# A change to a kernel

A Trainium2 kernel in raw Bass. Each change is traced through the code before it is run; then its result is given, and at the end why.

## The inputs

From the reference program:

~~~python
D_MODEL = 1024
BATCH = 1
SEQ = 512
DEPTH = 1
DEC_BATCH = 8
DEC_SEQ = 4
PAST_LEN = 2048
PAGE_SIZE = 128
N_HEADS = 8
N_KV_HEADS = 2
HEAD_DIM = 64
GQA_GROUP = N_HEADS // N_KV_HEADS
D_ATTN = N_HEADS * HEAD_DIM
D_CONV = D_MODEL - D_ATTN
D_MIX = D_ATTN + D_CONV
D_KV = N_KV_HEADS * HEAD_DIM
D_IN = D_ATTN + 2 * D_KV + 3 * D_CONV
CONV_WIDTH = 3
WINDOW = 128
BLOCK = 128
N_META = 16
N_BUCKETS = 32
MAX_DISTANCE = 128
D_FF = 2816
DN_ALPHA = (2 * DEPTH) ** 0.25
DN_BETA = (8 * DEPTH) ** -0.25
LN_EPS = 1e-5
kernel_name = "hymba_swa_shortconv_macaron_deepnorm_step"
_drawn_inputs = setup_inputs
def setup_inputs(seed: int = 0) -> dict:
    key = jax.random.key(seed)
    ks = jax.random.split(key, 16)
    nrm = lambda k, shape: jax.random.normal(k, shape, jnp.float32)
    x_prompt = nrm(ks[0], (BATCH, SEQ, D_MODEL))
    x_sample = nrm(ks[1], (DEC_BATCH, DEC_SEQ, D_MODEL))
    cache_k = nrm(ks[2], (DEPTH, DEC_BATCH, WINDOW, N_KV_HEADS, HEAD_DIM))
    cache_v = nrm(ks[3], (DEPTH, DEC_BATCH, WINDOW, N_KV_HEADS, HEAD_DIM)) * DN_BETA
    state_conv = nrm(ks[4], (DEPTH, DEC_BATCH, CONV_WIDTH - 1, D_CONV)) * DN_BETA
    meta_tokens = nrm(ks[5], (N_META, D_MODEL))
    rel_bias = 0.5 * nrm(ks[6], (N_BUCKETS, N_HEADS))
    col_scale = jnp.concatenate([
        jnp.ones((D_ATTN + D_KV,), jnp.float32),
        jnp.full((D_KV,), DN_BETA, jnp.float32),
        jnp.ones((2 * D_CONV,), jnp.float32),
        jnp.full((D_CONV,), DN_BETA, jnp.float32)])
    w_in = nrm(ks[7], (DEPTH, D_MODEL, D_IN)) * (D_MODEL ** -0.5) * col_scale
    conv_w = nrm(ks[8], (DEPTH, CONV_WIDTH, D_CONV)) * (CONV_WIDTH ** -0.5)
    attn_sink = nrm(ks[9], (DEPTH, N_HEADS))
    w_out = nrm(ks[10], (DEPTH, D_MIX, D_MODEL)) * (D_MIX ** -0.5) * DN_BETA
    ffn_w_gate = nrm(ks[11], (DEPTH, 2, D_MODEL, D_FF)) * (D_MODEL ** -0.5)
    ffn_w_up = nrm(ks[12], (DEPTH, 2, D_MODEL, D_FF)) * (D_MODEL ** -0.5) * DN_BETA
    ffn_w_down = nrm(ks[13], (DEPTH, 2, D_FF, D_MODEL)) * (D_FF ** -0.5) * DN_BETA
    ln_g = 1.0 + 0.02 * nrm(ks[14], (DEPTH, 3, D_MODEL))
    ln_b = 0.02 * nrm(ks[15], (DEPTH, 3, D_MODEL))
    return {"x_prompt": x_prompt, "x_sample": x_sample, "cache_k": cache_k,
            "cache_v": cache_v, "state_conv": state_conv, "meta_tokens": meta_tokens,
            "rel_bias": rel_bias, "w_in": w_in, "conv_w": conv_w, "attn_sink": attn_sink,
            "w_out": w_out, "ffn_w_gate": ffn_w_gate, "ffn_w_up": ffn_w_up,
            "ffn_w_down": ffn_w_down, "ln_g": ln_g, "ln_b": ln_b}
def setup_inputs(seed=0):
    import zlib
    import numpy as np
    out = dict(_drawn_inputs(seed))
    spreads = {}
    factors = {'meta_tokens': 3.589, 'rel_bias': 3.87, 'attn_sink': 8.0}
    for name, (base, spread) in spreads.items():
        noise = np.random.default_rng([zlib.crc32(name.encode()), seed]).standard_normal(out[name].shape)
        drawn = base * np.exp(spread * noise) if base else spread * noise
        out[name] = __import__('jax').numpy.asarray(drawn.astype(out[name].dtype))
    for name, factor in factors.items():
        out[name] = (out[name] * factor).astype(out[name].dtype)
    return out
~~~

## The kernel

This version passes the check below. Parts that the changes do not touch are left out, as marked.

~~~python
from contextlib import ExitStack
import numpy as np
import concourse.bass as bass
from concourse import mybir
from concourse.alu_op_type import AluOpType as ALU
ACT = mybir.ActivationFunctionType
F32 = mybir.dt.float32
F32R = mybir.dt.float32r
AX_X = mybir.AxisListType.X
P = 128
D_MODEL = 1024
SEQ = 512
# ... lines 13 to 15 left out
N_HEADS = 8
N_KV = 2
GQA = N_HEADS // N_KV
HEAD_DIM = 64
D_ATTN = N_HEADS * HEAD_DIM
D_CONV = D_MODEL - D_ATTN
D_KV = N_KV * HEAD_DIM
WINDOW = 128
# ... lines 24 to 30 left out
PROMPT = N_META + SEQ
SAMPLE = DEC_BATCH * DEC_SEQ
TOK = PROMPT + SAMPLE
HALF = TOK // 2
KT = D_MODEL // P
FT = D_FF // P
CT = D_CONV // P
XT = 112
N_XT = TOK // XT
# ... lines 40 to 44 left out
N_PAIRS = FT // 2 - 1
A_PAIRS = 4
A_TILES = 2 + 2 * A_PAIRS
H_TILES = FT - A_TILES
K_UNITS = (((0, 4), (4, 8), (8, A_TILES)), ((0, 4), (4, 8), (8, H_TILES)))
# ... lines 50 to 55 left out
def plan_units():
    out = []
    for f in range(2):
        out += [("gu", f, u) for u in range(4)]
        for chunk, pairs in enumerate((range(A_PAIRS), range(A_PAIRS, N_PAIRS))):
# ... lines 61 to 83 left out
QMAX = 124
SPAN = QMAX + WINDOW
S_COLS = WINDOW + SAMPLE
T_W = WINDOW - 1 + SPAN + 1
# ... lines 88 to 107 left out
def plan_steps():
    free, done, t = {}, {}, 0
    for n, unit in enumerate(UNITS):
# ... lines 111 to 116 left out
        elif unit[0] == "st":
            t += 1
            free[n] = t
        elif unit[0] == "dn":
# ... lines 121 to 137 left out
        elif unit[0] == "wi":
# ... lines 139 to 146 left out
FREE, DONE, T_WI = plan_steps()
T_WO = T_WI + 2 * len(WI_ORDER)
T_GU = (0, T_WO + 2 * KT)
def plan_slots():
    ring, last, slot, before = list(range(RING)), {}, [], []
    for n, unit in enumerate(UNITS):
        if n < U_WI:
            at = n % RING
        elif n < U_GU[1] + 4:
# ... lines 156 to 163 left out
def following(n):
    for m in range(n + 1, U_END):
        if BEFORE[m] == n:
            return m if m < U_ENDS[UNITS[n][1]] or m in (U_WI, U_WI + 1) else None
    return None
def plan_loads():
    keys = []
    for n, unit in enumerate(UNITS):
        if unit[0] != "st":
            keys.append((n, ""))
        elif unit[3] == 0:
            keys += [(n, b) for b in ("11", "12", "21", "22")]
    first_fixed, end_fixed = keys.index((U_WI, "")), keys.index((U_GU[1] + 3, "")) + 1
    last, total, at, before, arrived = {}, [0] * RAWS, {}, {}, {}
    for i, (n, b) in enumerate(keys):
        if i < first_fixed:
            r = i % RAWS
        elif i < end_fixed:
# ... lines 182 to 185 left out
        before[n, b] = last.get(r)
# ... lines 187 to 213 left out
    return r_at("wo", L - 2 + c // KT, c % KT) if L in (2, 3) else r_at(L // 4, 1, c, L % 2)
def sum_count(L, c):
    if L >= 2:
        return (KT - 1) * L + c + 1
    return 2 * (L + 1) if c < 2 else 3 + c + L * (KT - 3)
R_FREE = 4
def bias_constants():
    d = 2 * WINDOW - 1 - np.arange(T_W)
    valid = (d >= 0) & (d <= WINDOW)
    exact = N_BUCKETS // 2
    df = np.maximum(d, 1).astype(np.float32)
    large = exact + (np.log(df / np.float32(exact)) / np.float32(np.log(MAX_DISTANCE / exact))
                     * np.float32(N_BUCKETS - exact)).astype(np.int32)
    bucket = np.where(d < exact, np.maximum(d, 0), np.minimum(large, N_BUCKETS - 1))
    one_hot = ((np.arange(N_BUCKETS)[:, None] == bucket[None, :]) & valid[None, :]).astype(np.float32)
    mask = np.broadcast_to(np.where(valid, 0.0, MASKED).astype(np.float32), (N_HEADS, T_W))
    return one_hot, np.ascontiguousarray(mask)
def build(nc, x_prompt, x_sample, cache_k, cache_v, state_conv, meta_tokens, rel_bias, w_in, conv_w,
          attn_sink, w_out, w_gate, w_up, w_down, ln_g, ln_b, identity, one_hot, mask_row,
          y_prompt, y_sample, new_k_prompt, new_v_prompt, new_conv_prompt,
          new_k_sample, new_v_sample, new_conv_sample):
    ctx = ExitStack()
    with ctx:
        def sb(name, shape, dt=F32, stack=ctx):
            return stack.enter_context(nc.sbuf_tensor(name, shape, dt))
        def sem(name):
            return ctx.enter_context(nc.semaphore(name))
        x_res = sb("x_res", [P, KT, TOK])
        w_raw = sb("w_raw", [P, SLOTS, KT * P])
        w_hi = sb("w_hi", [P, SLOTS, KT * P], F32R)
        sums = ExitStack()
        w_sum = sb("w_sum", [P, SLOTS, KT * P], F32, sums)
        sums.close()
        w_lo = sb("w_lo", [P, SLOTS, KT * P], F32R)
        ident = sb("ident", [P, P])
        mean_of = sb("mean_of", [P, P])
        coef = sb("coef", [P, 64])
        sinks = sb("sinks", [P, N_HEADS])
        sink_row = sb("sink_row", [P, 1])
        eps = sb("eps", [P, 1])
        ln_sum = sb("ln_sum", [P, 2, HALF])
        ln_sq = sb("ln_sq", [P, 2, HALF])
        rstd = sb("rstd", [P, HALF])
        warm = sb("warm", [P, 8])
        silu_g = sb("silu_g", [P, 2, HALF])
        h_f32 = sb("h_f32", [P, 2, HALF])
        ffn = ExitStack()
        x_hi = sb("x_hi", [P, KT, TOK], F32R, ffn)
        x_lo = sb("x_lo", [P, KT, TOK], F32R, ffn)
        t_hi = sb("t_hi", [P, 3, QT, HALF], F32R, ffn)
        t_lo = sb("t_lo", [P, 3, QT, HALF], F32R, ffn)
        ffn_h = ExitStack()
        h_hi = sb("h_hi", [P, H_TILES, TOK], F32R, ffn_h)
        h_lo = sb("h_lo", [P, H_TILES, TOK], F32R, ffn_h)
        more_raw = sb("more_raw", [P, RAWS - SLOTS, KT * P], F32, ffn_h)
        more_hi = sb("more_hi", [P, RING - SLOTS, KT * P], F32R, ffn_h)
        more_sums = ExitStack()
        more_sum = sb("more_sum", [P, RING - SLOTS, KT * P], F32, more_sums)
        more_sums.close()
        more_lo = sb("more_lo", [P, RING - SLOTS, KT * P], F32R, ffn_h)
        ffn_h.close()
# ... lines 275 to 281 stand in the diff
        bias_row = sb("bias_row", [N_HEADS, T_W], F32, early)
        early.close()
        combos = ExitStack()
        sb("pad_to_combos", [P, (H_TILES + 2) * TOK], F32, combos)
        t_raw = sb("t_raw", [P, 4, QT, HALF], F32, combos)
        combos.close()
        ffn.close()
        late = ExitStack()
        y_rows = sb("y_rows", [XT, 6, D_MODEL], F32, late)
        g_row = sb("g_row", [XT, D_MODEL], F32, late)
        b_row = sb("b_row", [XT, D_MODEL], F32, late)
        row_stats = sb("row_stats", [XT, 6, 3, 6], F32, late)
        row_mv = sb("row_mv", [XT, 6, 2], F32, late)
        row_std = sb("row_std", [XT, 6], F32, late)
        row_rstd = sb("row_rstd", [XT, 6], F32, late)
        row_shift = sb("row_shift", [XT, 6], F32, late)
        sb("pad_to_mix", [P, 2 * KT * TOK - 8 * D_MODEL - 6 * 23], F32, late)
        mix_hi = sb("mix_hi", [P, KT, TOK], F32R, late)
        mix_lo = sb("mix_lo", [P, KT, TOK], F32R, late)
        v_tok = sb("v_tok", [P, 13, P], F32, late)
        ut = ExitStack()
        u_rows = sb("u_rows", [DEC_BATCH, 3, D_CONV], F32, ut)
        ut.close()
        taps = sb("taps", [P, 3, HALF], F32, late)
        conv = sb("conv", [P, 2, 2, HALF], F32, late)
        cg_sb = sb("cg_sb", [P, 2, 2, HALF], F32, late)
        kc_t = sb("kc_t", [P, DEC_BATCH, P], F32, late)
        vc = sb("vc", [P, DEC_BATCH, P], F32, late)
        q_diag = sb("q_diag", [P, 2, P], F32, late)
        row_max = sb("row_max", [P, 3, GQA], F32, late)
        neg_max = sb("neg_max", [P, 3, GQA], F32, late)
        row_sum = sb("row_sum", [P, 3, GQA], F32, late)
        sink_exp = sb("sink_exp", [P, 3, GQA], F32, late)
        r_den = sb("r_den", [P, 3, GQA], F32, late)
        p_t = sb("p_t", [P, 2, GQA * QMAX], F32, late)
        kc = ExitStack()
        kc_rows = sb("kc_rows", [P, DEC_BATCH, P], F32, kc)
        st_rows = sb("st_rows", [DEC_BATCH * 2, D_CONV], F32, kc)
        kc.close()
        probs = sb("probs", [P, 3, GQA, SPAN], F32, late)
        q_t = sb("q_t", [P, GQA, TOK], F32, late)
        k_t = sb("k_t", [P, TOK], F32, late)
        v_t = sb("v_t", [P, TOK], F32, late)
        bias = sb("bias", [P, N_HEADS, SPAN], F32, late)
        bias_s = sb("bias_s", [P, 2, S_COLS], F32, late)
        u_p = sb("u_p", [P, CT, PROMPT + 2], F32, late)
        u_s = sb("u_s", [P, CT, DEC_BATCH, DEC_SEQ + 2], F32, late)
        late.close()
        banks = ctx.enter_context(nc.psum_tensor("banks", [P, 8, 512], F32))
        acc = [banks[:, i, :] for i in range(4)]
        aux = [banks[:, 4 + i, :] for i in range(4)]
        bias_dram = nc.dram_tensor("bias_dram", (N_HEADS, QMAX, T_W), F32, kind="Internal").ap()
        weights_in = [sem(f"weights_in{i}") for i in range(RAWS)]
        x_in = [sem(f"x_in{i}") for i in range(N_XT)]
        consts_in = sem("consts_in")
        bias_out = sem("bias_out")
        bias_in = sem("bias_in")
        bias_s_in = sem("bias_s_in")
        kc_in = sem("kc_in")
        vc_in = sem("vc_in")
        outputs_out = sem("outputs_out")
# ... lines 343 to 345 left out
        steps_done = sem("steps_done")
# ... lines 347 to 349 left out
        table_ready = sem("table_ready")
# ... lines 351 to 454 left out
        def pair_banks(j):
            x = 2 * ((j if j < A_PAIRS else j - A_PAIRS) % 2)
            return banks[:, x:x + 2, 0:HALF], banks[:, 4:6, 0:HALF], banks[:, 6:8, 0:HALF]
        h0_sb, h1_sb, c22_sb = (silu_g, h_f32), ln_sum, ln_sq
        def pair_tiles(j):
            i = 2 + 2 * j if j < A_PAIRS else 2 * (j - A_PAIRS)
# ... lines 461 to 524 left out
        def _(sp):
# ... lines 526 to 550 left out
            def load_constants():
                for dst, src in ((hot, one_hot), (bias_row, mask_row), (rel_tab, rel_bias),
# ... lines 553 to 555 left out
                                 (sinks[:, :], bass.AP(tensor=attn_sink.tensor, offset=0, ap=[[0, P], [1, N_HEADS]]))):
                    sp.dma_start(dst if isinstance(dst, bass.AP) else dst[:, :], src).then_inc(consts_in, 16)
                for b in range(4):
                    sp.dma_start(sink_row[32 * b:32 * b + 32, :],
                                  bass.AP(tensor=attn_sink.tensor, offset=0,
                                          ap=[[1, N_HEADS], [0, DEC_SEQ], [1, 1]])).then_inc(consts_in, 16)
            def load_tokens(part):
                for t in X_PARTS[part]:
# ... lines 564 to 568 left out
                    if t == N_XT - 1:
                        sp.dma_start(x_rows[XT - SAMPLE:XT, t, :],
                                     x_sample.rearrange("b t n -> (b t) n")).then_inc(x_in[t], 16)
            def feed_forward(f):
# ... lines 573 to 583 left out
                for j in range(1, A_PAIRS):
# ... lines 585 to 587 left out
                for j in range(A_PAIRS, N_PAIRS):
                    pair(f, j)
                for n in down_units(f, 1):
                    if f == 1 and n == down_units(f, 1)[KU * (1 + 3)]:
                        sp.wait_ge(steps_done, FREE[down_units(f, 1)[0]])
                        for row, src in ((g_row, ln_g), (b_row, ln_b)):
                            sp.dma_start(row[:, :], bass.AP(tensor=src.tensor, offset=2 * D_MODEL, ap=[[0, XT], [1, D_MODEL]])
# ... lines 595 to 598 left out
            for n, (kind, c) in enumerate(WI_ORDER):
# ... lines 600 to 610 left out
                if n == U_WI + 7:
                    sp.wait_ge(steps_done, T_WI)
                    sp.dma_start(kc_rows[:, :, :], cache_k[0].rearrange("b s g e -> s b (g e)")).then_inc(kc_in, 16)
                    sp.dma_start(st_rows[:, :], state_conv[0].rearrange("b j n -> (b j) n")).then_inc(kc_in, 16)
                    sp.wait_ge(bias_out, 16)
                    sp.dma_start(bias[0:QMAX, :, :],
                                 bass.AP(tensor=bias_dram.tensor, offset=WINDOW - 1,
                                         ap=[[T_W - 1, QMAX], [QMAX * T_W, N_HEADS], [1, SPAN]])).then_inc(bias_in, 16)
                    for b in range(4):
                        rows = slice(32 * b, 32 * b + 32)
                        for j in range(2):
                            sp.dma_start(bias_s[rows, j, 0:WINDOW],
                                         bass.AP(tensor=bias_dram.tensor, offset=WINDOW - 1,
                                                 ap=[[QMAX * T_W, N_HEADS], [T_W - 1, DEC_SEQ], [1, WINDOW]])).then_inc(bias_s_in, 16)
                    sp.wait_ge(zero_done, 2)
                    for b in range(4):
                        rows = slice(32 * b, 32 * b + 32)
                        for j in range(2):
                            at = WINDOW + (4 * j + b) * DEC_SEQ
                            sp.dma_start(bias_s[rows, j, at:at + DEC_SEQ],
                                         bass.AP(tensor=bias_dram.tensor, offset=2 * WINDOW - 1,
                                                 ap=[[QMAX * T_W, N_HEADS], [T_W - 1, DEC_SEQ], [1, DEC_SEQ]])).then_inc(bias_s_in, 16)
# ... lines 633 to 660 left out
            for half in range(2):
                d, g = y_units(half, False), y_units(half, True)
                for t, b in d[:2] + g[:1] + d[2:] + g[1:]:
                    _, t0, w = Y_TILES[t]
                    feats = slice(b * D_MODEL // 2, (b + 1) * D_MODEL // 2)
# ... lines 666 to 677 left out
        def _(pe):
# ... lines 679 to 727 left out
            def unit_pair(n, accs, half, x0, run=1, chunks=range(KT)):
                x = x_operands(half, 0)
                for k0 in chunks[::run]:
                    for u in range(2):
# ... lines 732 to 736 left out
                        if k == KT - 1:
                            mm.then_inc(steps_done, 1)
            def parameters():
# ... lines 740 to 743 left out
                nc.tensor.matmul(aux[1][0:N_HEADS, 0:T_W], rel_tab[:, :], hot[:, :],
                                 start=True, stop=True).then_inc(params_t, 1)
            def gate_up_first(f):
# ... lines 747 to 752 left out
                else:
                    for v in range(4):
# ... lines 755 to 767 left out
                        mm.then_inc(steps_done, 1)
# ... lines 769 to 774 left out
            def pair_step(f, j, s):
                n, q, off = pair_unit(f, j) + s, N_PAIRS * f + j, N_META * f
                x, y, z = pair_banks(j)
                fresh = j in (0, A_PAIRS)
                pe.wait_ge(lo_ready, n + 1)
                if s == 0:
# ... lines 781 to 784 left out
                    elif j in (A_PAIRS, A_PAIRS + 1):
                        pe.wait_ge(r_done, r_at(f, 0, 6 + j - A_PAIRS, 1))
                    else:
                        pe.wait_ge(h0_done, q - 1)
                elif s == 1:
# ... lines 790 to 792 left out
                    elif j:
                        pe.wait_ge(r_done, r_at(f, 0, 5, 1))
                    elif f:
# ... lines 796 to 801 left out
                elif s == 2:
# ... lines 803 to 806 left out
                elif s == 3:
# ... lines 808 to 810 left out
                    elif j:
                        pe.wait_ge(r_done, r_at(f, 0, 4, 1))
                    elif f:
                        pe.wait_ge(std_done, 4)
                        pe.wait_ge(centered, 4 * KT)
                    else:
                        pe.wait_ge(coef_ready, 1)
                        pe.wait_ge(table_ready, 1)
                    if j == 0:
                        pe.wait_ge(combo_ready, 4 * f + 2)
                elif s == 4:
# ... lines 822 to 825 left out
                elif s == 5:
                    out, c0, b = y, 0, lambda t, k: t[0][:, QT + k, HALF:TOK]
                    pe.wait_ge(p5_copied, q + 1)
                else:
                    out, c0, b = x, off, lambda t, k: t[0][:, k, HALF + off:TOK]
# ... lines 831 to 841 left out
                mm.then_inc(steps_done, 1)
# ... lines 843 to 853 left out
            def hidden_made(f, chunk, ku):
                k1 = K_UNITS[chunk][ku][1]
                q = N_PAIRS * f + (A_PAIRS + k1 // 2 if chunk else (k1 - 2) // 2)
# ... lines 857 to 860 left out
            def down_both(f, chunk, cp):
                n0 = UNITS.index(("dn", f, chunk, cp, 0, None))
                q = N_PAIRS * f + (N_PAIRS if chunk else A_PAIRS)
                for ku in range(KU):
# ... lines 865 to 867 left out
                    for c in range(2):
                        for half in range(2):
                            if ku == 0:
                                if cp == 0:
                                    pe.wait_ge(c12_done, q) if c == 0 else pe.wait_ge(c11_done, q)
                                elif cp == 1:
# ... lines 874 to 877 left out
                            if ku == KU - 1:
                                mm.then_inc(steps_done, 1)
                    if ku < KU - 1:
                        mm.then_inc(steps_done, 1)
            def down_half(f, cp, half):
                n0 = UNITS.index(("dn", f, 1, cp, 0, half))
                for c in range(2):
                    if cp > 1:
                        pe.wait_ge(r_done, r_at(f, 1, 2 * cp - 2 + c, half))
                    elif half:
                        pe.wait_ge(r_done, r_at(f, 1, KT - 2 + c, 0))
                    else:
                        pe.wait_ge(h0_done, N_PAIRS * (f + 1) - 1)
                    for ku in range(KU):
                        pe.wait_ge(lo_ready, n0 + ku + 1)
                        mm = down_part(n0 + ku, c, half)
                        if c == 1 or ku == KU - 1:
                            mm.then_inc(steps_done, 1)
# ... lines 896 to 907 left out
            def feed_forward(f):
                gate_up_first(f)
                for j in range(A_PAIRS):
# ... lines 911 to 914 left out
                for j in range(A_PAIRS, N_PAIRS):
# ... lines 916 to 941 left out
            def wi_step(m):
# ... lines 943 to 958 left out
                mm.then_inc(steps_done, 1)
# ... lines 960 to 979 left out
            def scores(a):
# ... lines 981 to 983 left out
                if b == "s":
                    pe.wait_ge(qd_ready, 1)
                    nc.tensor.matmul(aux[0][:, WINDOW:S_COLS], q_diag[:, g, :], k_t[:, PROMPT:TOK],
# ... lines 987 to 1068 left out
            for k in range(WO_STEPS):
# ... lines 1070 to 1076 left out
                elif k < 3:
# ... lines 1078 to 1088 left out
                products(acc[wo_bank(k)], n, range(2, KT), *mix, t0=2).then_inc(steps_done, 1)
# ... lines 1090 to 1103 left out
        def _(act):
            def weight_hi(n):
                k = tiles_of(n) * P
                act.wait_ge(weights_in[RAW[n, ""]], ARRIVED[n, ""])
                if BEFORE[n] is not None:
                    act.wait_ge(steps_done, FREE[BEFORE[n]])
                nc.scalar.activation(split_hi(n, 1)[:, 0, 0:k], raw((n, ""), 1)[:, 0, 0:k], ACT.Copy).then_inc(hi_ready, 1)
            def block_hi(f, j, s):
# ... lines 1112 to 1117 left out
                elif s == 3:
                    act.wait_ge(s1_summed[j % 2], 32 * ((N_PAIRS * f + j) // 2 + 1))
                else:
                    act.wait_ge(blocks_summed, 3 * (N_PAIRS * f + j) + {2: 1, 4: 2, 5: 3}[s])
                if BEFORE[n] is not None:
                    act.wait_ge(steps_done, FREE[BEFORE[n]])
                nc.scalar.activation(split_hi(n, 1), src, ACT.Copy).then_inc(hi_ready, 1)
            def next_hi(n):
                if n is None:
                    return
                if UNITS[n][0] == "st":
                    block_hi(*UNITS[n][1:])
                else:
                    weight_hi(n)
            def silu(f, half, ab, first=False):
                m = 4 * f + 2 * half + ab
                act.wait_ge(steps_done, DONE["gu", f, 2 * ab, half])
                if m >= 2 or not first:
                    act.wait_ge(h_done, m - 1)
                nc.scalar.activation(silu_g[:, ab, 0:width(half, f)], acc[2 * ab][:, 0:width(half, f)], ACT.Silu).then_inc(silu_done, 1)
            def hidden_hi(f, half, ab):
                m = 4 * f + 2 * half + ab
                act.wait_ge(h_done, m + 1)
                nc.scalar.activation(h_hi[:, ab, cols(half, f)], h_f32[:, ab, 0:width(half, f)], ACT.Copy).then_inc(h_hi_done, 1)
            def combination_hi(f, i):
                act.wait_ge(combined, 4 * f + i + 1)
                if i < 3:
                    dst = t_hi[:, i, :, :]
                else:
                    act.wait_ge(steps_done, FREE[U_GU[f] + 3])
                    dst = x_hi[:, 0:QT, HALF:TOK]
                nc.scalar.activation(dst, t_raw[:, i, :, :], ACT.Copy).then_inc(combo_hi, 1)
            def gate_up_first(f, ahead=0):
                n = U_GU[f] + 4
                if ahead < 1:
                    silu(f, 0, 0, first=f == 0)
                hidden_hi(f, 0, 0)
                if ahead < 2:
                    silu(f, 0, 1, first=f == 0)
                hidden_hi(f, 0, 1)
                if f == 0:
                    next_hi(n)
                    next_hi(n + 1)
                    combination_hi(f, 1)
                    silu(f, 1, 0)
                    combination_hi(f, 0)
                    next_hi(n + 2)
                else:
                    bias_residual(3, range(0, QT))
                    silu(f, 1, 0)
                    bias_residual(3, range(QT, KT))
                    next_hi(n + 2)
                    combination_hi(f, 1)
                    combination_hi(f, 0)
                hidden_hi(f, 1, 0)
                silu(f, 1, 1)
                next_hi(n + 3)
                product_copy(f, 0, 0)
                hidden_hi(f, 1, 1)
                combination_hi(f, 2)
                next_hi(n + 4)
# ... lines 1179 to 1187 stand in the diff
                act.wait_ge(steps_done, FREE[n])
                if s == 0:
                    if j == 0:
                        act.wait_ge(h_done, 4 * f + 4)
                    elif j == 1:
                        act.wait_ge(h_ready, 4 * f + 4)
                    else:
                        act.wait_ge(h0_ready, q - 1)
                    nc.scalar.activation(h0_sb[q % 2][:, :, :], x, ACT.Copy).then_inc(p1_copied, 1)
                elif s == 2:
                    if j:
                        act.wait_ge(h1_done, q)
                    elif f:
                        act.wait_ge(var_done, 4)
                    nc.scalar.activation(h1_sb[:, :, :], x, ACT.Copy).then_inc(u2_copied, 1)
                else:
                    if j:
                        act.wait_ge(h1_done, q)
                    nc.scalar.activation(c22_sb[:, :, :], y, ACT.Copy).then_inc(p5_copied, 1)
# ... lines 1207 to 1213 stand in the diff
                    nc.scalar.activation(h1_sb[:, :, :], h1_sb[:, :, :], ACT.Silu).then_inc(silu_h1, 1)
# ... lines 1215 to 1221 stand in the diff
                elif s == 5:
                    act.wait_ge(h1_done, q + 1)
                    nc.scalar.activation(h_hi[:, pair_tiles(j), HALF:TOK], h1_sb[:, :, :], ACT.Copy).then_inc(h1_hi_done, 1)
            def ln_square(L, chunks=range(KT)):
                for c in chunks:
                    act.wait_ge(centered, KT * L + c + 1)
                    if c < 4 and 3 * L + c // 2:
                        act.wait_ge(sq_pool, 3 * L + c // 2)
                    nc.scalar.activation(squares_of(L, c), x_res[:, c, ln_cols(L)], ACT.Square).then_inc(squared, 1)
            def sqrt_table(L):
                nc.scalar.activation(warm[:, L:L + 1], eps[:, :], ACT.Sqrt)
            def ln_std(L):
                act.wait_ge(var_done, L + 1)
                if L >= 1:
                    act.wait_ge(scaled, KT * L)
                nc.scalar.activation(rstd[:, 0:ln_width(L)], aux[1][:, 0:ln_width(L)], ACT.Sqrt, bias=eps[:, :]).then_inc(std_done, 1)
            def ln_hi(L, chunks):
                for c in chunks:
                    act.wait_ge(scaled, 8 * L + c + 1)
                    b = B0 + 8 * (L // 2) + c
                    nc.scalar.activation(x_hi[:, c, ln_cols(L)], x_res[:, c, ln_cols(L)], ACT.Identity,
                                         bias=coef[:, b:b + 1]).then_inc(x_hi_done, 1)
            def bias_residual(L, chunks):
                for c in chunks:
                    act.wait_ge(x_ready, KT * (2 + L) + c + 1)
                    b = B0 + 8 * (L // 2) + c
                    x = x_res[:, c, ln_cols(L)]
                    nc.scalar.activation(x, x, ACT.Identity, bias=coef[:, b:b + 1]).then_inc(res_biased, 1)
            def rows_std(t):
                w = Y_TILES[t][2]
                act.wait_ge(mv_done, t + 1)
                nc.scalar.activation(row_std[0:w, t:t + 1], row_mv[0:w, t, 1:2], ACT.Sqrt, bias=eps[0:w, :]
                                     ).then_inc(row_std_done, 1)
            def rows_norm(t, b):
                w = Y_TILES[t][2]
                act.wait_ge(row_shift_done, t + 1)
                act.wait_ge(rows_t, rows_count(t, b))
                nc.scalar.activation(y_rows[0:w, t, 512 * b:512 * b + 512], y_bank(t, b)[0:w, :], ACT.Identity,
                                     scale=row_rstd[0:w, t:t + 1], bias=row_shift[0:w, t:t + 1]).then_inc(rows_normed, 1)
            def down(f):
                units = down_units(f, 1)
                for i, n in enumerate(units):
                    e = i - KU * C_PAIRS
                    if f == 0 and e == 0:
                        ln_square(0)
                        sqrt_table(0)
                    if f == 0 and e == 3:
                        ln_std(0)
                    if f == 0 and e in LN_PIECES:
                        ln_hi(0, LN_PIECES[e][:2])
                    next_hi(following(n))
                    if f == 0 and e in LN_PIECES:
                        ln_hi(0, LN_PIECES[e][2:])
                    if f == 0 and e in (7, 8):
                        bias_residual(0, range(4 * (e - 7), 4 * (e - 6)))
                    if f == 1 and e == 3:
                        for t in range(3):
                            rows_std(t)
                    if f == 1 and e == 5:
                        rows_norm(*y_units(0, True)[0])
                        rows_norm(*y_units(0, True)[1])
            def feed_forward(f):
                if f == 1:
                    act.wait_ge(outputs_out, 16 * MIXER_OUTS)
                    next_hi(U_GU[1] + 4)
                    next_hi(U_GU[1] + 5)
                    ln_square(3)
                    sqrt_table(3)
                    ln_std(3)
                    silu(f, 0, 0)
                    ln_hi(3, range(0, 4))
                    silu(f, 0, 1)
# ... lines 1294 to 1306 stand in the diff
            act.dma_start(ident[:, :], identity).then_inc(ident_in, 16)
            def token_copy(part, c):
                cs = x_cols(part)
                act.wait_ge(xt_done, KT * part + c + 1)
                nc.scalar.activation(x_res[:, c, cs], x_bank(part, c)[:, 0:cs.stop - cs.start], ACT.Copy).then_inc(x0_act, 1)
            def token_hi(part, c):
                cs = x_cols(part)
                act.wait_ge((x0_dve, x0_act)[c % 2], (KT * part + c) // 2 + 1)
                nc.scalar.activation(x_hi[:, c, cs], x_res[:, c, cs], ACT.Copy).then_inc(x_hi_done, 1)
            act.wait_ge(memset_done, 2)
            nc.scalar.activation(warm[:, 7:8], eps[:, :], ACT.Silu)
            for c in range(1, KT, 2):
                token_copy(0, c)
                token_hi(0, c - 1)
                if c == 1:
                    weight_hi(0)
                token_hi(0, c)
                if c == 3:
                    weight_hi(1)
            weight_hi(2)
            weight_hi(3)
            for c in range(1, KT, 2):
                token_copy(1, c)
                token_hi(1, c - 1)
                token_hi(1, c)
                if c == 3:
                    silu(0, 0, 0, first=True)
            feed_forward(0)
            def evacuate(m):
                u, half = WI_STEPS[m]
                kind, c = WI_ORDER[u]
                act.wait_ge(steps_done, T_WI + m + 1)
                src = acc[z_bank(m)][:, 0:width(half, z_late(m))]
                if kind == "cg":
                    if c >= 2:
                        act.wait_ge(z_dve, step_count("h", c - 2, half))
                    dst = cg_sb[:, half, c % 2, :]
                else:
                    dst = {"k": k_t, "v": v_t}[kind][:, cols(half)] if kind != "q" else q_t[:, c, cols(half, 1)]
                nc.scalar.activation(dst, src, ACT.Copy).then_inc(z_act, 1)
            def gate_hi(m):
                u, half = WI_STEPS[m]
                c = WI_ORDER[u][1]
                e = BG_ORDER.index((c, half))
                act.wait_ge(z_dve, z_count(m, "dve"))
                nc.scalar.activation(mix_hi[:, 4 + c, cols(half, 1)], h_f32[:, e % 2, 0:width(half, 1)], ACT.Copy
                                     ).then_inc(gated_hi, 1)
            def copy_probs(a):
                b, g = ITEMS[a]
                act.wait_ge(pt_done, a + 1)
                if a >= 1:
                    act.wait_ge(att_done, a)
                if b == "s":
                    nc.scalar.activation(p_t[:, 0, 0:P], aux[2][:, 0:P], ACT.Copy).then_inc(pt_copied, 1)
                    nc.scalar.activation(p_t[0:SAMPLE, 1, 0:P], aux[3][0:SAMPLE, 0:P], ACT.Copy).then_inc(pt_copied, 1)
                    return
                q0, nq = BLOCKS[b]
                la = min(WINDOW, q0) or nq
                src = aux[2] if q0 else aux[3]
                nc.scalar.activation(p_t[0:la, 0, 0:GQA * nq], src[0:la, 0:GQA * nq], ACT.Copy).then_inc(pt_copied, 1)
                nc.scalar.activation(p_t[0:nq, 1, 0:GQA * nq], aux[3][0:nq, 0:GQA * nq], ACT.Copy).then_inc(pt_copied, 1)
# ... lines 1368 to 1393 left out
            def attention(k, odd):
# ... lines 1395 to 1399 left out
                elif 1 <= k < len(ITEMS) + 1:
                    exps(k - 1)
            def split_after(step):
                for n in range(U_WI + SLOTS, U_GU[1] + SLOTS):
                    if FREE[BEFORE[n]] == step + 1:
# ... lines 1405 to 1416 left out
            for m in range(4, len(WI_STEPS)):
# ... lines 1418 to 1422 left out
                elif kind != "h":
# ... lines 1424 to 1468 left out
        def _(dve):
# ... lines 1470 to 1476 left out
            def block_sum(f, j, i):
                n0, q = pair_unit(f, j), N_PAIRS * f + j
                a11, a12, a21, a22 = [raw((n0, b), 1) for b in ("11", "12", "21", "22")]
                s2 = split_sum(n0 + 2)
                if i == 2:
                    dve.wait_ge(s1_summed[j % 2], 32 * (q // 2 + 1))
                    if BEFORE[n0 + 2] is not None:
                        dve.wait_ge(steps_done, FREE[BEFORE[n0 + 2]])
                    out, a, b, op = s2, a21, a11, ALU.subtract
                elif i == 0:
# ... lines 1487 to 1511 left out
            def hidden(f, half, ab, first=False):
                m = 4 * f + 2 * half + ab
                dve.wait_ge(silu_done, m + 1)
                dve.wait_ge(steps_done, DONE["gu", f, 2 * ab + 1, half])
# ... lines 1516 to 1526 left out
            def combination(f, i):
                b11, b12 = x_res[:, 0:QT, 0:HALF], x_res[:, 0:QT, HALF:TOK]
                b21, b22 = x_res[:, QT:KT, 0:HALF], x_res[:, QT:KT, HALF:TOK]
                if f and i < 2:
                    dve.wait_ge(res_biased, 3 * KT + (QT if i == 0 else KT))
                if i in (1, 3):
                    dve.wait_ge(combined, 4 * f + (1 if i == 1 else 2))
                a, b = ((b12, b11), (b22, t_raw[:, 0, :, :]), (b22, b12), (b21, t_raw[:, 1, :, :]))[i]
                nc.vector.tensor_tensor(t_raw[:, i, :, :], a, b, ALU.subtract).then_inc(combined, 1)
            def combination_lo(f, i):
                dve.wait_ge(combo_hi, 4 * f + (1, 0, 2, 3)[i] + 1)
                lo, hi = ((t_lo[:, i, :, :], t_hi[:, i, :, :]) if i < 3 else
                          (x_lo[:, 0:QT, HALF:TOK], x_hi[:, 0:QT, HALF:TOK]))
                nc.vector.tensor_tensor(lo, t_raw[:, i, :, :], hi.bitcast(F32), ALU.subtract).then_inc(combo_ready, 1)
            def gate_up_first(f, ahead=0):
                n = U_GU[f] + 4
                if ahead < 1:
                    hidden(f, 0, 0, first=f == 0)
                hidden_lo(f, 0, 0)
                if ahead < 2:
                    hidden(f, 0, 1, first=f == 0)
                hidden_lo(f, 0, 1)
                if f == 0:
                    next_lo(n)
                    next_lo(n + 1)
                    combination(f, 0)
                    combination(f, 1)
                    combination_lo(f, 1)
                    block_sum(f, 0, 2)
                    hidden(f, 1, 0)
                    block_sum(f, 0, 0)
                    block_sum(f, 0, 3)
                else:
                    block_sum(f, 0, 2)
                    combination(f, 0)
                    hidden(f, 1, 0)
                    combination(f, 1)
                    block_sum(f, 0, 0)
                    combination_lo(f, 1)
                    block_sum(f, 0, 3)
                next_lo(n + 2)
                combination_lo(f, 0)
                hidden(f, 1, 1)
                next_lo(n + 3)
                if f == 0:
                    parameters()
                hidden_lo(f, 1, 0)
                combination(f, 2)
                combination_lo(f, 2)
                next_lo(n + 4)
                combination(f, 3)
                next_lo(n + 5)
                hidden_lo(f, 1, 1)
                combination_lo(f, 3)
            def pair_step(f, j, s):
                n, q, off = pair_unit(f, j) + s, N_PAIRS * f + j, N_META * f
                x, y, z = pair_banks(j)
                h0, tiles = h0_sb[q % 2], pair_tiles(j)
                if s == 1:
                    dve.wait_ge(steps_done, FREE[n])
# ... lines 1587 to 1597 stand in the diff
                elif s == 6:
                    dve.wait_ge(steps_done, FREE[n])
                    dve.wait_ge(silu_h0, q + 1)
                    nc.vector.scalar_tensor_tensor(h0[:, :, off:HALF], h0[:, :, off:HALF], 0.5, x[:, :, off:HALF],
                                                   ALU.mult, ALU.mult).then_inc(h0_done, 1)
                next_lo(following(n))
                if s == 5:
                    dve.wait_ge(silu_h1, q + 1)
                    dve.wait_ge(c22_done, q + 1)
                    nc.vector.scalar_tensor_tensor(h1_sb[:, :, :], h1_sb[:, :, :], 0.5, c22_sb[:, :, :],
                                                   ALU.mult, ALU.mult).then_inc(h1_done, 1)
                elif s == 6:
                    dve.wait_ge(h1_hi_done, q + 1)
                    nc.vector.tensor_tensor(h_lo[:, tiles, HALF:TOK], h1_sb[:, :, :],
                                            h_hi[:, tiles, HALF:TOK].bitcast(F32), ALU.subtract).then_inc(h1_ready, 1)
                    dve.wait_ge(h0_hi_done, q + 1)
                    nc.vector.tensor_tensor(h_lo[:, tiles, off:HALF], h0[:, :, off:HALF],
                                            h_hi[:, tiles, off:HALF].bitcast(F32), ALU.subtract).then_inc(h0_ready, 1)
            def residual_first(f, c, half):
                dve.wait_ge(steps_done, DONE[f, 0, c, half])
                x = x_res[:, c, cols(half, f)]
                nc.vector.scalar_tensor_tensor(x, x, ALPHA, banks[:, down_bank(0, c, half), 0:width(half, f)],
                                               ALU.mult, ALU.add).then_inc(r_done, 1)
            def residual(L, c, bank, step, first=False, last=False):
                half = L % 2
                dve.wait_ge(steps_done, step)
                x = x_res[:, bass.ds(c, 1), ln_cols(L)]
                a = banks[:, bank, 0:ln_width(L)].unsqueeze(1)
                s = ln_sum[:, half:half + 1, 0:ln_width(L)]
                if L in (2, 3):
                    nc.vector.scalar_tensor_tensor(x, x, ALPHA, a, ALU.mult, ALU.add).then_inc(r_done, 1)
                else:
                    dve.wait_ge(r_done, r_at(L // 4, 0, c, half))
                    nc.vector.tensor_tensor(x, x, a, ALU.add).then_inc(r_done, 1)
                if last or L >= 3 or first:
                    return
                dve.wait_ge(r_done, r_count(L, c))
                if c == 1:
                    if L >= 2:
                        dve.wait_ge(var_done, L - 1)
                    nc.vector.tensor_tensor(s, x_res[:, bass.ds(0, 1), ln_cols(L)], x, ALU.add).then_inc(sum_done, 2)
                else:
                    dve.wait_ge(sum_done, sum_count(L, c - 1))
                    nc.vector.tensor_tensor(s, s, x, ALU.add).then_inc(sum_done, 1)
            def ln_center(L, chunks=range(KT)):
                dve.wait_ge(mean_done, L + 1)
                for c in chunks:
                    x = x_res[:, c, ln_cols(L)]
                    nc.vector.tensor_tensor(x, x, mean_bank(L)[:, 0:ln_width(L)], ALU.subtract).then_inc(centered, 1)
            def ln_sum_squares(L):
                s = squares_of(L, 4)
                for c in range(5, KT):
                    dve.wait_ge(squared, KT * L + c + 1)
                    if c >= 6:
                        dve.wait_ge(sq_dve, 3 * L + c - 5)
                    nc.vector.tensor_tensor(s, s, squares_of(L, c), ALU.add).then_inc(sq_dve, 1)
            def ln_rstd(L):
                dve.wait_ge(std_done, L + 1)
                nc.vector.reciprocal(rstd[:, 0:ln_width(L)], rstd[:, 0:ln_width(L)]).then_inc(rstd_done, 1)
                dve.wait_ge(rstd_done, L + 1)
# ... lines 1658 to 1709 left out
            def down_first(f):
                if f:
                    dve.wait_ge(res_biased, 4 * KT)
                for n in down_units(f, 0):
# ... lines 1714 to 1718 left out
                    next_lo(following(n))
            def down(f):
                for i, n in enumerate(down_units(f, 1)):
# ... lines 1722 to 1740 left out
                    next_lo(following(n))
# ... lines 1742 to 1760 left out
            def parameters():
# ... lines 1762 to 1764 left out
                nc.vector.tensor_tensor(bias_row[:, :], bias_row[:, :], aux[1][0:N_HEADS, 0:T_W], ALU.add
                                        ).then_inc(table_ready, 1)
            def feed_forward(f):
# ... lines 1768 to 1779 left out
                for j in range(A_PAIRS):
# ... lines 1781 to 1783 left out
                for j in range(A_PAIRS, N_PAIRS):
# ... lines 1785 to 1787 left out
            nc.vector.memset(mean_of[:, :], 1.0 / D_MODEL).then_inc(memset_done, 1)
# ... lines 1789 to 1826 left out
            def conv_input(m):
                u, half = WI_STEPS[m]
                c = WI_ORDER[u][1]
                dve.wait_ge(steps_done, T_WI + m + 1)
# ... lines 1831 to 1843 left out
            def gate(m):
# ... lines 1845 to 1847 left out
                dve.wait_ge(steps_done, T_WI + m + 1)
# ... lines 1849 to 1919 left out
            def attention(k, odd):
# ... lines 1921 to 1925 left out
                elif 1 <= k < len(ITEMS) + 1:
                    denominators(k - 1)
            def split_after(step):
                for n in range(U_WI + SLOTS, U_GU[1] + SLOTS):
                    if FREE[BEFORE[n]] == step + 1:
                        weight_lo(n)
            dve.wait_ge(steps_done, T_WI)
# ... lines 1933 to 1936 left out
            for m in range(len(WI_STEPS)):
# ... lines 1938 to 1945 left out
                if m == AB - 1:
                    dve.wait_ge(z_act, z_count(AB - 1, "act"))
                    dve.wait_ge(zero_done, 2)
                    for kv in range(N_KV):
                        rows = slice(kv * HEAD_DIM, (kv + 1) * HEAD_DIM)
                        for h in range(GQA):
                            dst = q_diag[rows, :, :].rearrange("p j (b g t) -> p (j b) g t", b=4, t=DEC_SEQ)[:, :, GQA * kv + h]
                            last = nc.vector.tensor_copy(
                                dst, q_t[rows, h, PROMPT:TOK].rearrange("p (b t) -> p b t", t=DEC_SEQ))
# ... lines 1955 to 1957 left out
            for k in range(WO_STEPS):
# ... lines 1959 to 1963 left out
                if k == 0:
                    dve.wait_ge(steps_done, T_WO)
# ... lines 1966 to 1995 left out
        def _(pool):
# ... lines 1997 to 2040 left out
            for j in range(N_PAIRS):
# ... lines 2042 to 2056 left out
            for j in range(1, N_PAIRS):
# ... lines 2058 to 2069 left out
_OUTS = [(1, SEQ, D_MODEL), (DEC_BATCH, DEC_SEQ, D_MODEL), (1, 1, WINDOW, N_KV, HEAD_DIM),
# ... lines 2071 to 2085 left out
~~~

## The check

Each version is built for the chip and then run in the instruction-level simulator with its race detector on. The run must end, and the outputs must be finite and agree with the reference within bounds. A version can fail by a data race, a semaphore race, a deadlock, NaN or inf, wrong values, a read of memory that it has not written, or a refusal by the build. The simulator fills memory that was never written with NaN and refuses most reads of bytes that still belong to an earlier tile. The race detector takes semaphore waits and drains, with what follows from them, as order. Queue order serves between TensorE's matmuls and transposes, except in the row-tile case below; on another engine it does not order a compute instruction's write after an earlier compute instruction's read, whatever the distance. It also counts as data races, when nothing orders them, two engines on one PSUM bank and 32-partition quadrant, reads included; two matmuls from different row tiles of one tiling mode into one bank and quadrant; and two Pool instructions in which different Q7 cores both read or both write the same 16 partitions, the cores being counted from each operand's start partition. A wait on an engine's compute instruction covers its earlier compute instructions. Most reads of SBUF or PSUM bytes last written under another tensor's name are refused, padding included.

## Change 1, to the kernel above

~~~diff
--- before.py
+++ after.py
@@ -275,7 +275,7 @@
         early = ExitStack()
         sb("pad_to_h", [P, 2 * TOK], F32, early)
         x_rows = sb("x_rows", [XT, N_XT, D_MODEL], F32, early)
-        sb("pad_to_last_h", [P, (2 * H_TILES - 4) * TOK - N_XT * D_MODEL], F32, early)
+        sb("pad_to_last_h", [P, (2 * H_TILES - 2) * TOK - N_XT * D_MODEL], F32, early)
         param_rows = sb("param_rows", [60, P], F32, early)
         rel_tab = sb("rel_tab", [N_BUCKETS, N_HEADS], F32, early)
         hot = sb("hot", [N_BUCKETS, T_W], F32, early)
@@ -1179,9 +1179,8 @@
                 next_hi(n + 5)
                 product_copy(f, 0, 2)
                 combination_hi(f, 3)
-                if f == 0:
-                    act.wait_ge(table_ready, 1)
-                    act.dma_start(bias_dram, bias_row[:, :].unsqueeze(1).to_broadcast([N_HEADS, QMAX, T_W])).then_inc(bias_out, 16)
+                next_hi(following(n))
+                product_copy(f, 0, 3)
             def product_copy(f, j, s):
                 n, q = pair_unit(f, j) + s, N_PAIRS * f + j
                 x, y, z = pair_banks(j)
@@ -1207,7 +1206,7 @@
             def pair_step(f, j, s):
                 n, q, off = pair_unit(f, j) + s, N_PAIRS * f + j, N_META * f
                 h0 = h0_sb[q % 2]
-                if s == 3 or (s in (0, 2) and j):
+                if s in (0, 2, 3) and j:
                     product_copy(f, j, s)
                 elif s == 5:
                     act.wait_ge(c12_done, q + 1)
@@ -1215,7 +1214,8 @@
                 elif s == 6:
                     act.wait_ge(h0_done, q + 1)
                     nc.scalar.activation(h_hi[:, pair_tiles(j), off:HALF], h0[:, :, off:HALF], ACT.Copy).then_inc(h0_hi_done, 1)
-                next_hi(following(n))
+                if s or j:
+                    next_hi(following(n))
                 if s == 1:
                     act.wait_ge(c11_done, q + 1)
                     nc.scalar.activation(h0[:, :, off:HALF], h0[:, :, off:HALF], ACT.Silu).then_inc(silu_h0, 1)
@@ -1294,13 +1294,16 @@
                     ln_hi(3, range(4, KT))
                 gate_up_first(f, ahead=f + 1)
                 for j in range(A_PAIRS):
-                    if f == 0 and j == A_PAIRS - 1:
-                        act.wait_ge(bias_out, 16)
                     for s in range(7):
                         pair_step(f, j, s)
+                if f == 0:
+                    act.wait_ge(table_ready, 1)
+                    act.dma_start(bias_dram, bias_row[:, :].unsqueeze(1).to_broadcast([N_HEADS, QMAX, T_W])).then_inc(bias_out, 16)
                 for n in down_units(f, 0):
                     next_hi(following(n))
                 for j in range(A_PAIRS, N_PAIRS):
+                    if f == 0 and j == N_PAIRS - 1:
+                        act.wait_ge(bias_out, 16)
                     for s in range(7):
                         pair_step(f, j, s)
                 down(f)
@@ -1587,11 +1590,11 @@
                     dve.wait_ge(p1_copied, q + 1)
                     nc.vector.tensor_tensor(h0[:, :, off:HALF], h0[:, :, off:HALF], z[:, :, off:HALF], ALU.add
                                             ).then_inc(c11_done, 1)
-                elif s == 4:
-                    dve.wait_ge(steps_done, FREE[n])
+                if s == (4 if j else 1):
+                    dve.wait_ge(steps_done, FREE[n - s + 4])
                     dve.wait_ge(p5_copied, q + 1)
                     nc.vector.tensor_tensor(c22_sb[:, :, :], c22_sb[:, :, :], x, ALU.add).then_inc(c22_done, 1)
-                elif s == 5:
+                if s == 5:
                     dve.wait_ge(steps_done, FREE[n])
                     dve.wait_ge(u2_copied, q + 1)
                     nc.vector.tensor_tensor(h1_sb[:, :, :], h1_sb[:, :, :], y, ALU.add).then_inc(c12_done, 1)
~~~

### Trace

1. The hunks, in diff order.
- `pad_to_last_h` grows by 2*TOK words. This moves `param_rows`, `rel_tab`, `hot` and `bias_row`.
- ACT `gate_up_first`: the `table_ready` wait and the `bias_dram` store go. `next_hi(following(n))` and `product_copy(f, 0, 3)` come in (`c22_sb`, bank y, `p5_copied`).
- ACT `pair_step`: pair 0 no longer copies at s == 3.
- ACT `pair_step`: pair 0 no longer calls `next_hi` at s == 0.
- ACT `feed_forward`: the store of `bias_row` moves after pair 3, and the `bias_out` wait moves from before pair 3 to before pair 9.
- DVE `pair_step`: for j == 0 the c22 sum runs at s == 1 with `FREE[n - s + 4]`. Two `elif` become `if`.

2. Sizes first. TOK = 16 + 512 + 32 = 560, HALF = 280, N_XT = 5. D_FF = 2816 gives FT = 22, so N_PAIRS = 10, A_TILES = 10 and H_TILES = 12. T_W = 127 + 252 + 1 = 380. `h_hi` and `h_lo` take 12*560 words each, 24*560 = 13440 together, from the point where `early` also begins, since `ffn_h.close()` returns that space.

3. Old place of the tables: 2*560 + 5*1024 + (20*560 - 5*1024) = 22*560 = 12320 words after the start of `h_hi`. That is `h_lo` tile 10. The tables take 128 + 8 + 380 + 380 = 896 words per partition, inside the 1120 words of tiles 10 and 11. `t_raw` starts at 14*560 and takes 4*4*280 = 4480 words = 8*560, so it ends at 22*560 as well. The old place is clear of it. Tiles 10 and 11 are first written by `pair_tiles(9)` = 2*(9-4) = 10, so the old tables fit their gap.

4. New place: 2*560 + 5120 + (22*560 - 5120) = 24*560 = 13440 words. That is exactly where `h_lo` ends. The next tensor in `ffn_h` is `more_raw`, of shape [P, RAWS - SLOTS, KT*P]. So the tables now lie on `more_raw[:, 0, ...]`: `param_rows` at words 0 to 127, `rel_tab` at 128 to 135, `hot` at 136 to 515 and `bias_row` at 516 to 895 of that slot's 1024. Allocation padding could shift this slightly but could not move it back by two tiles.

5. Is that raw slot idle while the tables live? `plan_loads` gives every key before `first_fixed` the slot `r = i % RAWS`. `w_raw` holds only SLOTS of the RAWS slots, so the first extra slot is r = SLOTS and is met at i = SLOTS, then at every RAWS-th key after it. In feed-forward 0 the keys are four "gu" units, then four blocks per pair: 4 + 4*4 = 20 by the end of pair 3. The space left bounds RAWS. `x_res`, `x_hi`, `x_lo`, the t tiles and the h tiles take 17920 + 35840 + 26880 + 53760 = 134400 bytes, and about 11 KB of small tensors come on top. That leaves some twenty 4 KiB slots for raw, high and low parts together, so RAWS cannot approach 20. The slot is therefore loaded, and loaded again, before the store of `bias_row` that now stands after pair 3.

6. What orders those loads against the tables? `load_constants` issues the DMAs into `hot`, `bias_row` and `rel_tab` on `sp` with `.then_inc(consts_in, 16)` and no wait inside. The weight loads signal `weights_in[r]`. Their `before[n, b]` names only the earlier key of the same raw slot, so slot reuse is planned without any knowledge of the tables. The body of the loading helper and the place of the `load_constants` call are left out. The Trainium skill, DMA page, states that two DMAs through one engine or queue are not ordered and that only a completion semaphore orders them. The slot's DMA and the table DMA thus write the same bytes, with no printed wait joining them.

7. Could a chain through consumers order them by chance? The tables stay live from their load, through `nc.tensor.matmul(aux[1][0:N_HEADS, 0:T_W], rel_tab[:, :], hot[:, :]`, through the DVE add into `bias_row`, to the ACT DMA after pair 3. A reload of the slot follows the split of its previous key. The units of pairs 0 to 3 need such reloads before ACT issues that DMA. So some load falls inside the table lifetime, and even a fully ordered one would leave bytes last written as `more_raw`. `hot` or `bias_row` would then be read under the wrong name. One of the two faults occurs wherever the load call stands.

8. The tables for a zero-sized `more_raw`: if RAWS equalled SLOTS, the tables would fall on `more_hi`, which ACT writes for ring slots from SLOTS up. The overlap would remain.

9. The rest of the change, ACT against PE. For f = 0, n = U_GU[0] + 4 is unit n0. Old order: copies 0 and 2, `combination_hi(3)`, then `next_hi(following(n0))` in `pair_step` s == 0. The new order is the same, followed by copy 3. Copy 3 waits `FREE[n0+3]`. PE step 3 needs `lo_ready` n0 + 4, `combo_ready` 2 and `table_ready`. DVE reaches `next_lo(n + 3)` and `parameters()` in its own `gate_up_first`, without needing copy 3. This closes.

10. DVE at j == 0, s == 1: after c11 it waits `FREE[n0+4]` and `p5_copied` 1. Is there a cycle? `next_lo(n + 4)` and `next_lo(n + 5)` precede, and ACT gives copy 3 before its wait on `c11_done`. PE step 4 reuses x after copy 2, though its waits at lines 822 to 825 are left out. The printed lines show no cycle. c22 is summed once: at s == 4 with j == 0 the test compares with 1. `elif s == 6` now hangs on `if s == 5` and still runs.

11. `c22_sb` for f = 1: `ln_sq` was squared and summed earlier. Copy 2 stands before copy 3 on ACT and waits `var_done` 4, which covers that use. With j ≥ 1, `s in (0, 2, 3)` copies as before.

12. `bias_out` at pair 9: it would have protected `h_lo` tiles 10 and 11, which the tables no longer occupy. Nothing protects `more_raw`.

13. Forecast: the reordering of pair 0 closes on the lines shown, but the new pad puts the constant tables onto an active weight slot. The unordered DMA writes of the tables and of the weights are expected to be met first, as a data race. A refused read of bytes written under another name is the close alternative.

Verdict before the run: it fails with a data race (chance of passing: 5 in 100).

### Result

The version failed with a data race.

~~~text
RaceCondition: Single-core race (core 0)
WRITE(hot) without proper synchronization with prior op WRITE(more_raw) that updates weights_in4 to 16, but this WRITE only waited on weights_in4 >= 0. Both are SDMA packets (numbered per (queue, engine) ring, over the whole run, in the order their producers registered them): prior is packets on HWDGE queue of SP (qSPDynamicHW) engines 0,1,2,3,4,5,6,7,8,9,10,11,12,13,14,15 (#11 on engine 0); current is packets on HWDGE queue of SP (qSPDynamicHW) engines 0,1,2,3,4,5,6,7,8,9,10,11,12,13,14,15 (#15 on engine 0): the two DMAs spray these bytes over their engines differently (or the simulator does  [cut]
Prior Instruction I-63 :  SP DMACopy out=[dt.float32@more_raw_set:[[4096, 128], [256, 4], [1, 256]]] in=[dt.float32@in_ffn_w_gate_set+256:[[2816, 128], [360448, 4], [1, 256]]] queue=qSPDynamicHW mode=Copy oob_is_err=True cce_op=AluOpType.bypass single_packet=False ant_dge_precooked=True  update:S[weights_in4]+=16
Current Instruction I-67 :  SP DMACopy out=[dt.float32@hot_set:[[380, 32], [1, 380]]] in=[dt.float32@in_one_hot_set:[[380, 32], [1, 380]]] queue=qSPDynamicHW mode=Copy oob_is_err=True cce_op=AluOpType.bypass single_packet=False ant_dge_precooked=True  update:S[consts_in]+=16
~~~

## Trying a fix

Step 6 found it: I-63 loads `more_raw`, signalling `weights_in4`; I-67 loads `hot` with only `weights_in4 >= 0`. Its row step 4096 means four extra slots, over whose first step 4 lays `hot`. The message is cut after the spray remark. Restoring the pad's -4 returns the tables to idle tiles.

~~~diff
--- before.py
+++ after.py
@@ -276,5 +276,5 @@
         sb("pad_to_h", [P, 2 * TOK], F32, early)
         x_rows = sb("x_rows", [XT, N_XT, D_MODEL], F32, early)
-        sb("pad_to_last_h", [P, (2 * H_TILES - 2) * TOK - N_XT * D_MODEL], F32, early)
+        sb("pad_to_last_h", [P, (2 * H_TILES - 4) * TOK - N_XT * D_MODEL], F32, early)
         param_rows = sb("param_rows", [60, P], F32, early)
         rel_tab = sb("rel_tab", [N_BUCKETS, N_HEADS], F32, early)
~~~

The tables take 896 of the 1120 words in h_lo tiles 10 and 11, clear of t_raw and more_raw. Only pair 9 writes those tiles; ACT waits on bias_out first, and DVE follows through h1_hi_done, so the moved wait still covers the store. The total space is as before the change. The remaining risk is the early c22 sum and copy 3, whose PE waits at step 4 are partly left out; the printed order closes. Chance of passing: 88 in 100.

The patched version passed the check.

The run confirms that taking the pad back to `2 * H_TILES - 4` removes the race and that the rest of the change passes with it; the patched version was not run on a chip. The patch cures the fault by removing the overlap and adds no order. It gives up only the pad line: the pair 0 reordering, the later store and the later `bias_out` wait stay. No other printed place needs mending.

## Why change 1 failed

The deciding rule is on the Trainium skill's DMA page: a queue does not order two DMAs' writes, and a wait for the first one's full completion count does. Before the change no weight load wrote under the tables. They lay on `h_lo` tiles 10 and 11, which pair 9 writes first, and ACT had waited on `bias_out` before pair 3.

A chip would be harmed too (not run). Whichever DMA lands last, a weight block or a table is destroyed, and the next load of that raw slot hits `bias_row`, which stays live until after pair 3.

The trace in hindsight. The forecast was right, and by the real cause. Step 4 decided it with the 13440-word sum; steps 5 and 6 added the active slot and the missing wait.

The message settles step 8's doubt: `more_raw` is not empty. Step 6 left the place of the `load_constants` call open, and the message shows the load of `hot` after the weight load on the SP queue. Step 7's alternative, a read under the wrong name, was not reached.

Steps 9 and 10 leaned on left-out PE waits. The patched version keeps that reordering and passed, so the simulator found no deadlock or race there.

To carry over. When a pad that places a tensor in shared space changes size, recompute the tensor's new start and end in words. Check that nothing else writes those bytes during the tensor's whole lifetime, and that their uses before and after it are ordered against it, for a DMA most simply by a wait for its full completion count.
